# A change to a kernel

A Trainium2 kernel in raw Bass. Each change is traced through the code before it is run; then its result is given, and at the end why.

## The inputs

From the reference program:

~~~python
D_MODEL = 1024
BATCH = 1
SEQ = 2048
DEPTH = 2
CHUNK = 64
D_MIX = D_MODEL
HEAD_DIM = 64
ATT_WIDTH = D_MIX // 2
ATT_HEADS = ATT_WIDTH // HEAD_DIM
ATT_KV_HEADS = ATT_HEADS // 4
ATT_GROUP = ATT_HEADS // ATT_KV_HEADS
KV_WIDTH = ATT_KV_HEADS * HEAD_DIM
WINDOW = 128
WINDOW_CHUNKS = WINDOW // CHUNK
POOL_WIDTH = D_MIX // 4
POOL_WINDOWS = (2, 4, 8, 16)
POOL_GROUPS = len(POOL_WINDOWS)
POOL_GROUP_DIM = POOL_WIDTH // POOL_GROUPS
RET_WIDTH = D_MIX // 4
RET_HEADS = RET_WIDTH // HEAD_DIM
ROPE_BASE = 10000.0
IN_SIZES = (ATT_WIDTH, KV_WIDTH, KV_WIDTH, POOL_WIDTH, RET_WIDTH, RET_WIDTH, RET_WIDTH, RET_WIDTH)
D_IN = sum(IN_SIZES)
IN_SPLITS = [int(s) for s in np.cumsum(IN_SIZES)[:-1]]
N_EXPERTS = 32
N_EXPERT_GROUPS = 8
EXPERTS_PER_GROUP = N_EXPERTS // N_EXPERT_GROUPS
TOP_K = 2
D_EXPERT = D_MODEL // 2
EPS = 1e-6
kernel_name = "hybrid_swa_pool_retention_grouped_moe"
_drawn_inputs = setup_inputs
def setup_inputs(seed: int = 0) -> dict:
    key = jax.random.key(seed)
    ks = jax.random.split(key, 16)
    f32 = jnp.float32
    n = lambda k, shape, sc: jax.random.normal(k, shape, f32) * sc
    return {
        "x": n(ks[0], (BATCH, SEQ, D_MODEL), 1.0),
        "norm_mix": 1.0 + n(ks[1], (DEPTH, D_MODEL), 0.1),
        "w_in": n(ks[2], (DEPTH, D_MODEL, D_IN), D_MODEL ** -0.5),
        "q_norm": 1.0 + n(ks[3], (DEPTH, HEAD_DIM), 0.1),
        "k_norm": 1.0 + n(ks[4], (DEPTH, HEAD_DIM), 0.1),
        "sinks": n(ks[5], (DEPTH, ATT_HEADS), 0.5),
        "pool_w": n(ks[6], (DEPTH, POOL_GROUPS, POOL_GROUP_DIM, POOL_GROUP_DIM), POOL_GROUP_DIM ** -0.5),
        "pool_scale": 1.0 + n(ks[7], (DEPTH, POOL_WIDTH), 0.1),
        "w_out": n(ks[8], (DEPTH, D_MIX, D_MODEL), 0.5 * D_MIX ** -0.5),
        "norm_ffn": 1.0 + n(ks[9], (DEPTH, D_MODEL), 0.1),
        "router_w": n(ks[10], (D_MODEL, N_EXPERTS), D_MODEL ** -0.5),
        "router_b": n(ks[11], (N_EXPERTS,), 0.01),
        "w_gate": n(ks[12], (DEPTH, N_EXPERTS, D_MODEL, D_EXPERT), D_MODEL ** -0.5),
        "w_up": n(ks[13], (DEPTH, N_EXPERTS, D_MODEL, D_EXPERT), D_MODEL ** -0.5),
        "w_down": n(ks[14], (DEPTH, N_EXPERTS, D_EXPERT, D_MODEL), 0.5 * D_EXPERT ** -0.5),
    }
def setup_inputs(seed=0):
    import zlib
    import numpy as np
    out = dict(_drawn_inputs(seed))
    spreads = {}
    factors = {'sinks': 6.636}
    for name, (base, spread) in spreads.items():
        noise = np.random.default_rng([zlib.crc32(name.encode()), seed]).standard_normal(out[name].shape)
        drawn = base * np.exp(spread * noise) if base else spread * noise
        out[name] = __import__('jax').numpy.asarray(drawn.astype(out[name].dtype))
    for name, factor in factors.items():
        out[name] = (out[name] * factor).astype(out[name].dtype)
    return out
~~~

## The kernel

This version passes the check below. Parts that the changes do not touch are left out, as marked.

~~~python
from contextlib import ExitStack
import numpy as np
import concourse.bass as bass
from concourse import mybir
P = 128
SEQ, D, DEPTH = 2048, 1024, 2
TILES = SEQ // P
DC = D // P
DIN = 2048
HD = 64
QW, KVW, UW, RW = 512, 128, 256, 256
Q0, K0, V0 = 0, QW, QW + KVW
U0 = V0 + KVW
RQ0 = U0 + UW
RV0, RG0 = RQ0 + 2 * RW, RQ0 + 3 * RW
NE, DE = 32, 512
FC = DE // P
NT = 168
WIDTHS = (NT,) * 6 + (160,) * 2 + (155,) * 2 + (150,) * 3 + (140,) * 3 + (135,) * 8 + (P,) * 8
# ... lines 20 to 23 left out
REST = WIDTHS[0] - P
GMAX = max(GROUPS)
PIECE = D // 4
ROUNDS = -(-SEQ // NT)
STRIDE = ROUNDS * NT
PADS = 512
# ... lines 30 to 36 stand in the diff
U32 = mybir.dt.uint32
ALU = mybir.AluOpType
ACT = mybir.ActivationFunctionType
# ... lines 40 to 47 stand in the diff
    _at += _n
NCONST = _at
def constant_arrays():
    c = np.zeros((P, NCONST), np.float64)
    def put(name, a):
        at, n = CONSTS[name]
        c[:, at:at + n] = np.asarray(a, np.float64).reshape(P, n)
    i, j = np.arange(P)[:, None], np.arange(P)[None, :]
    put("ident", i == j)
# ... lines 57 to 71 stand in the diff
        g[h % 2, :, h // 2] = gamma[h] ** P
    put("fold", i % 32 == np.arange(32)[None, :])
    put("gamma", g)
    put("rev8", np.tile(8 - np.arange(8), (P, 1)))
    put("slot0", np.tile(STRIDE * np.arange(NE), (P, 1)))
    put("thr", np.tile(np.arange(ROUNDS), (P, 1)))
    put("keys", np.tile(32 - np.arange(32) + FIRST * 32 * (np.arange(32) == 0), (P, 1)))
    put("place32", np.tile(np.arange(32), (P, 1)))
    put("per_width", np.tile(1.0 / np.array(WIDTHS), (P, 1)))
    put("offset", np.tile((1.015 + FIRST * (np.arange(32) == 0)) / np.array(WIDTHS), (P, 1)))
    put("token", i)
    put("ahead", np.tile((np.arange(4)[None, :] < np.arange(4)[:, None]).reshape(1, 16), (P, 1)))
    put("quarter", np.tile(i // 32, (1, GMAX)))
    put("spare", 4 * (SEQ + PADS // 2 + 32 * np.arange(GMAX)[None, :] + i % 32))
    freq = (1.0 / (10000.0 ** (np.arange(32) / 32.0)).astype(np.float32)).astype(np.float32)
    ang = (np.arange(SEQ, dtype=np.float32)[:, None] * freq[None, :]).astype(np.float64)
    at = (np.arange(SEQ) % P + 1)[:, None]
    scale = np.concatenate([gamma[None] ** at, gamma[None] ** -at * HD ** -0.5], 1)
    rot = np.stack([np.cos(ang), np.sin(ang)], 1)[:, :, None, :] * scale[:, None, :, None]
    pads = np.zeros((NE * STRIDE, 2), np.int32)
    pads[:, 0] = 4 * (SEQ + np.arange(NE * STRIDE) % (PADS // 2))
    return {"consts": c.astype(np.float32), "rot": rot.reshape(SEQ, 512).astype(np.float32),
            "pads": pads}
def by_quarters(a, axis):
    n = a.ndim - axis - 1
    a = a.reshape(a.shape[:axis] + (4, DC, 32) + a.shape[axis + 1:])
    return a.swapaxes(axis + 1, axis + 2).reshape(a.shape[:axis] + (D,) + a.shape[a.ndim - n:])
def by_chunks(a):
    return a.reshape(a.shape[:-1] + (4, DC, 32)).swapaxes(-3, -2).reshape(a.shape)
def small_parameters(norm_mix, norm_ffn, q_norm, k_norm, sinks, pool_w, pool_scale, router_w, router_b):
    both = lambda a: np.concatenate([a, a], 1)[:, :, None]
    per_chunk = lambda a: a.reshape(DEPTH, -1, P).transpose(0, 2, 1)
    heads = sinks.reshape(DEPTH, 2, 2, 2).transpose(0, 2, 3, 1)
# ... lines 105 to 111 stand in the diff
    return np.ascontiguousarray(np.concatenate(
        [by_quarters(norm_mix, 1).reshape(DEPTH, P, DC), per_chunk(norm_ffn), both(q_norm), both(k_norm), heads, maps,
         per_chunk(pool_scale), router, bias, by_quarters(norm_ffn, 1).reshape(DEPTH, P, DC)], 2))
def program(nc, x, small, w_in, w_out, w_gate, w_up, w_down, consts_d, rot_d, pads_d, out):
# ... lines 116 to 118 left out
    with ExitStack() as ctx:
        def sb(name, cols, dt=F32):
            return ctx.enter_context(nc.sbuf_tensor(name, [P, cols], dt))
        def sem(name):
            return ctx.enter_context(nc.semaphore(name))
        bank = [ctx.enter_context(nc.psum_tensor(f"bank{i}", [P, 512], F32)) for i in range(8)]
        bA, bB, bC, bD, bE, bF, bIP0, bIP1 = bank
        bIP = [bIP0, bIP1]
        cst = sb("cst", NCONST)
        def const(name, p0=0, p1=P):
# ... lines 129 to 137 stand in the diff
        wexp = wts[:, :].rearrange("p (b g n) -> p b g n", b=2, g=3)
        par = sb("par", 2 * DC + 2 + 8 + 256 + 2 + 256 + 32 + DC)
        gmix8, gffn = par[:, 0:8], par[:, 8:16]
        qg, kg, sink = par[:, 16:17], par[:, 17:18], par[:, 18:26]
        pw = par[:, 26:282].rearrange("p (j e) -> p j e", j=2)
        pscale = par[:, 282:284]
        rw = par[:, 284:540].rearrange("p (d e) -> p d e", d=DC)
# ... lines 145 to 155 left out
        rf = [stat[:, 62 + k:63 + k] for k in range(2)]
# ... lines 157 to 160 left out
        def part(phase, n):
            at = used[phase]
            used[phase] = at + n
            assert used[phase] <= ARENA, used
            return arena[:, at:at + n]
        xf, xq = part("mix", D), part("mix", D)
        xr = [part("mix", D) for _ in range(2)]
        xT, hT = (part("mix", D).rearrange("p (d n) -> p d n", d=DC) for _ in range(2))
        proj = [part("mix", DIN) for _ in range(2)]
        h2n, h2T = part("mix", D), part("mix", D).rearrange("p (d n) -> p d n", d=DC)
        sq, qn, kn = part("mix", 640), part("mix", 512), part("mix", 256)
        rivals = sq[:, 0:256].rearrange("p (g j k) -> p g j k", g=8, j=4)
        keys, hot_keys, ranks, count = sq[:, 0:32], sq[:, 32:96], sq[:, 96:98], sq[:, 98:102]
        rk = part("mix", 512)
        rtmp = part("mix", 1024).rearrange("p (n h d) -> p n h d", n=4, h=8)
        rt = [part("mix", 512).rearrange("p (n h d) -> p n h d", n=2, h=8) for _ in range(2)]
        qT = part("mix", 512).rearrange("p (g c j n) -> p g c j n", g=2, c=2, j=2)
        kTr = part("mix", 512).rearrange("p (g c r n) -> p g c r n", g=2, c=2, r=2)
        rT = part("mix", 512).rearrange("p (j n) -> p j n", j=4)
# ... lines 180 to 189 stand in the diff
        yc = part("mix", 256)
        squares = part("mix", 512).bitcast(mybir.dt.bfloat16)
        eg, sg = part("mix", 256), part("mix", 256)
        mixT = part("mix", D).rearrange("p (d n) -> p d n", d=DC)
        es, sc, bi, losses = (part("mix", 32) for _ in range(4))
        r32, oh1, oh2, pick, slots, junk = (part("mix", 32) for _ in range(6))
        g2, g2n = part("mix", 16).rearrange("p (g k) -> p g k", g=8), part("mix", 16).rearrange("p (g k) -> p g k", g=8)
        g8 = [part("mix", 8) for _ in range(6)]
        slotf = part("mix", 2)
        sloti = [sb(f"sloti{b}", 2, I32) for b in range(2)]
        pay = [sb(f"pay{b}", 4, I32) for b in range(2)]
        xg, ysb = ([part("moe", GMAX * PIECE) for _ in range(2)] for _ in range(2))
        xT_all = [part("moe", DC * 32 * GMAX) for _ in range(2)]
        sgm_all, hTm_all = (part("moe", FC * NT) for _ in range(2))
        rows0 = [xg[0][:, 0:D], ysb[0][0:REST, 0:D]]
        piece = part("moe", NE * GMAX).bitcast(I32).rearrange("p (i g) -> p i g", i=NE)
        consts_full, pad_rows = sem("consts_full"), sem("pad_rows")
        par_full, wout_full = sem("par_full"), sem("wout_full")
        win_full = [sem(f"win_full{n}") for n in range(4)]
        xr_full, rt_full = ([sem(f"{n}_full{b}") for b in range(2)] for n in ("xr", "rt"))
        xf_full, xq_full, xq_turned = sem("xf_full"), sem("xq_full"), sem("xq_turned")
        x_stored, h_stored, table_clear = sem("x_stored"), sem("h_stored"), sem("table_clear")
        w_full = [[sem(f"w_full{g}{b}") for b in range(2)] for g in range(3)]
        tab_full = [sem(f"tab_full{j}") for j in range(4)]
        slots_written, added = sem("slots_written"), sem("added")
        gathered = [sem(f"gathered{b}") for b in range(2)]
        tab0_in, tabq_in, rows0_in = sem("tab0_in"), sem("tabq_in"), [sem(f"rows0_in{k}") for k in range(2)]
        pe_rows0, xT_part = sem("pe_rows0"), sem("xT_part")
        sumsq_f, rf_ready, hT_ready = sem("sumsq_f"), sem("rf_ready"), sem("hT_ready")
        proj_psum, proj_ready = sem("proj_psum"), sem("proj_ready")
        qk_ready, rope_ready, pe_qkrT = sem("qk_ready"), sem("rope_ready"), sem("pe_qkrT")
        qkT_ready, rT_ready, pe_scores = sem("qkT_ready"), sem("rT_ready"), sem("pe_scores")
        neg_max, exp_done, probs_ready = sem("neg_max"), sem("exp_done"), sem("probs_ready")
# ... lines 223 to 229 stand in the diff
        pe_parts, h2T_half, r2_ready, sumsq_2, h2n_ready = sem("pe_parts"), sem("h2T_half"), sem("r2_ready"), sem("sumsq_2"), sem("h2n_ready")
        parts_read, exp_router, picks_ready, pe_rank = sem("parts_read"), sem("exp_router"), sem("picks_ready"), sem("pe_rank")
        rank_read = sem("rank_read")
        slots_ready = sem("slots_ready")
        passed = sem("passed")
        slots_free = sem("slots_free")
        rounds_ready, keys_ready, pe_order = sem("rounds_ready"), sem("keys_ready"), sem("pe_order")
        gu_done, down_done = sem("gu_done"), sem("down_done")
        x_turned, xT_ready = sem("x_turned"), sem("xT_ready")
        y_turned, y_scaled = sem("y_turned"), sem("y_scaled")
        silu_done, hid_ready = sem("silu_done"), sem("hid_ready")
        x_adds = sem("x_adds")
# ... lines 242 to 250 left out
        def windows(tile, at, n, stride, w):
            g = -(-w // 32)
            step = w // g
            first = tile[:, at:at + 32]
# ... lines 255 to 261 left out
        def wait_alone(e, s, value):
            e.wait_ge(s, value)
            e.sem_inc(passed, 1)
# ... lines 265 to 289 left out
        def _(e):
# ... lines 291 to 293 left out
            with e.Fori(0, DEPTH) as l:
                h0 = e.snap(halves)
                def load_x(dst, full, t):
                    with e.If(l == 0):
                        e.dma_start(dst, x[rows(t), :]).then_inc(full, 16)
                    with e.Else():
                        e.dma_start(dst, out[rows(t), :]).then_inc(full, 16)
# ... lines 301 to 325 left out
                def rest():
                    e.dma_start(win[:, 3], w_in[bass.ds(l, 1), :, 1536:2048].rearrange(
                        "o (p d) c -> p (o d) c", p=P)).then_inc(win_full[3], 16)
                    e.dma_start(wout[:, :, :], w_out[bass.ds(l, 1)].rearrange(
                        "o (d p) c -> p (o d) c", p=P)).then_inc(wout_full, 16)
# ... lines 331 to 337 left out
                def step(s, b, front, back, tail):
# ... lines 339 to 345 left out
                    if front:
                        if tail:
                            wait_alone(e, rope_ready, t0 - 1)
# ... lines 349 to 414 left out
            e.wait_ge(pad_rows, PADS // P * 32)
        @block.gpsimd
        def _(e):
# ... lines 418 to 424 stand in the diff
            e.memset(tab, 0)
            e.memset(tab0, 0)
            e.tensor_copy(quarter[:, :], const("quarter"))
            e.drain()
            e.tensor_copy(tab[:, :, :, 0], const("spare").unsqueeze(1).to_broadcast([P, NE, GMAX]))
# ... lines 430 to 434 left out
            with e.Fori(0, DEPTH) as l:
                def step(s, b, front, back, tail):
                    t0 = l * TILES + s
                    o = 1 - b
                    if back:
# ... lines 440 to 443 left out
                    if front:
                        wait_alone(e, proj_ready, t0 * 4 + 3)
                        wait_alone(e, rt_full[b], half_count(l, s, b))
                        src = proj[b][:, RQ0:RQ0 + 512].rearrange("p (h k d) -> p h k d", h=8, k=2)
                        dst = rk.rearrange("p (h k d) -> p h k d", h=8, k=2)
                        cos, sin = rt[b][:, 0], rt[b][:, 1]
                        if back:
                            wait_alone(e, pe_ykv, t0)
                        e.tensor_tensor(rtmp[:, 0], src[:, :, 0], cos, ALU.mult)
                        e.tensor_tensor(rtmp[:, 1], src[:, :, 1], sin, ALU.mult)
                        e.tensor_tensor(rtmp[:, 2], src[:, :, 0], sin, ALU.mult)
                        e.tensor_tensor(rtmp[:, 3], src[:, :, 1], cos, ALU.mult)
# ... lines 456 to 469 stand in the diff
                    if tail:
                        wait_alone(e, slots_ready, t0 - 1)
                        for k in range(2):
                            e.indirect_dma_start(
                                table, bass.IndirectOffsetOnAxis(ap=sloti[b][:, k:k + 1].bitcast(U32), axis=0),
                                pay[b][:, 2 * k:2 * k + 2], None).then_inc(slots_written, 16)
                        wait_alone(e, slots_written, (t0 - 1) * 32)
                        e.nop().then_inc(slots_free, 1)
# ... lines 478 to 482 left out
                with e.Fori(0, R):
# ... lines 484 to 488 left out
                    def gather_rows(turn):
# ... lines 490 to 492 left out
                        for k, n in enumerate((P, REST)):
                            e.indirect_dma_start(rows0[k], None, hrows, bass.IndirectOffsetOnAxis(
                                ap=row0[0:n, k:k + 1].bitcast(U32), axis=0)).then_inc(rows0_in[k], 16)
                    def gather(i, b, w):
# ... lines 497 to 503 left out
                        for g in range(GATHERS[i]):
                            e.indirect_dma_start(xg[b][:, g * PIECE:(g + 1) * PIECE], None, hpieces, bass.IndirectOffsetOnAxis(
                                ap=piece[:, i, g:g + 1].bitcast(U32), axis=0)).then_inc(gathered[b], 16)
                    def add(i, b, w):
# ... lines 508 to 510 left out
                        for g in range(GROUPS[i]):
                            wait_alone(e, y_scaled, turn * TURN_GROUPS + groups_to(i) + g + 1)
                            e.indirect_dma_start(opieces, bass.IndirectOffsetOnAxis(
                                ap=piece[:, i, g:g + 1].bitcast(U32), axis=0), ysb[b][:, g * PIECE:(g + 1) * PIECE], None,
                                compute_op=ALU.add).then_inc(added, 16)
                        wait_alone(e, added, (turn * TURN_GROUPS + groups_to(i + 1)) * 16)
                        e.nop().then_inc(x_adds, 1)
                    def expert(i, half, b, w):
                        gather(i, b, w)
                        if i >= 2:
                            add(i - 2, b, WIDTHS[i - 2])
                    experts(expert)
                    for i in (NE - 2, NE - 1):
                        add(i, i % 2, WIDTHS[i])
# ... lines 525 to 527 left out
        def _(e):
# ... lines 529 to 532 left out
            a = nc.scalar.activation
            with e.Fori(0, DEPTH) as l:
                e.wait_ge(par_full, (l + 1) * 16)
                def sumsq_front(s, b):
# ... lines 537 to 542 stand in the diff
                    if back:
                        e.wait_ge(pe_qkrT, t0)
                        for g in range(2):
                            a(qT[:, g].rearrange("p c j n -> p j c n"),
                              bC[:, 256 * g:256 * g + 256].rearrange("p (j c n) -> p j c n", j=2, c=2), ACT.Copy, scale=qgs[:, 0:1])
                        a(kTr[:, :, :, o], bD[:, 0:256].rearrange("p (g c n) -> p g c n", g=2, c=2), ACT.Copy,
                          scale=kg).then_inc(qkT_ready, 1)
                        e.wait_ge(proj_ready, t0 * 4)
                        a(eg, proj[o][:, RG0:RG0 + RW], ACT.Exp, scale=-1.0).then_inc(exp_gate, 1)
                    if front:
                        if has_next(s):
                            e.wait_ge(rf_ready, t0 + 1)
                            sumsq_front(s + 1, o)
# ... lines 556 to 561 stand in the diff
                            for g in range(4):
                                n = 4 * k + g
                                a(pr[:, k, g], (bC, bD)[k][:, g * P:(g + 1) * P], ACT.Exp, bias=stat[:, 16 + n:17 + n],
                                  scale=1.0, accum_out=stat[:, 24 + n:25 + n])
# ... lines 566 to 572 stand in the diff
                            a(h2T[:, 4:8], bB[:, :].rearrange("p (d n) -> p d n", d=4), ACT.Copy).then_inc(h2T_half, 1)
                        e.wait_ge(pe_parts, t0 - 1)
                        a(logits4, bA[:, 0:P], ACT.Copy).then_inc(parts_read, 1)
                        e.wait_ge(r2_ready, t0 - 1)
                        e.wait_ge(pe_router, t0 - 1)
                        a(es, bA[:, 256:288], ACT.Exp, scale=stat[:, 1:2]).then_inc(exp_router, 1)
                    if back:
                        e.wait_ge(pe_ykv, t0)
                        for k in range(2):
# ... lines 582 to 587 stand in the diff
                        e.wait_ge(pe_pT, t0)
# ... lines 589 to 598 stand in the diff
                    if back:
                        e.wait_ge(pe_pv, t0)
                        a(mixT[:, 0:4].rearrange("p j n -> p (j n)"), bF[:, :], ACT.Copy).then_inc(attn_ready, 1)
# ... lines 602 to 605 left out
                with e.Fori(0, R):
# ... lines 607 to 610 left out
                    for d in range(4, DC):
                        a(xT_at(0, w0)[:, d, 0:P], bB[:, (d - 4) * P:(d - 3) * P], ACT.Copy, scale=gffn8[:, d:d + 1])
                    e.drain().then_inc(xT_part, 1)
                    def y_scale(i, b):
# ... lines 615 to 617 left out
                        for g in range(GROUPS[i]):
                            y = ysb[b][:, g * PIECE:(g + 1) * PIECE]
                            a(y, y, ACT.Copy, scale=tab[:, i, g, 1:2].bitcast(F32)).then_inc(y_scaled, 1)
# ... lines 621 to 635 left out
        def _(e):
            v = nc.vector
            e.nop().then_inc(rank_read, 1)
            e.nop().then_inc(slots_free, 2)
            e.nop().then_inc(gu_done, 4)
            e.nop().then_inc(down_done, 2)
            e.nop().then_inc(y_turned, 1)
# ... lines 643 to 646 left out
            def rstd(dst, src, n):
                w = dst.shape[1]
                val, y, t = newton[:, 0:w], newton[:, 16:16 + w], newton[:, 32:32 + w]
                v.tensor_scalar(val, src, 1.0 / n, EPS, ALU.mult, ALU.add)
# ... lines 651 to 653 left out
                v.tensor_scalar(y.bitcast(I32), t.bitcast(I32), -1.0, float(0x5f3759df), ALU.mult, ALU.add)
                e.drain()
                for k in range(3):
# ... lines 657 to 660 left out
                    v.scalar_tensor_tensor(out=dst if k == 2 else y, in0=t, scalar=1.5, in1=y, op0=ALU.add, op1=ALU.mult)
                    e.drain()
            def bc(ap, shape):
                return ap.to_broadcast(shape)
# ... lines 665 to 675 stand in the diff
                e.drain()
                def xT_of(s):
                    e.wait_ge(xq_full, (l * TILES + s + 1) * 64)
                    v.transpose(xT.rearrange("p d (g n) -> p g d n", g=4), xq)
                    e.drain().then_inc(xq_turned, 1)
                def hT_of(s):
                    v.tensor_tensor(hT, xT, bc(gmix8.unsqueeze(2), [P, DC, P]), ALU.mult).then_inc(hT_ready, 1)
# ... lines 683 to 686 left out
                def norm_2(s, o):
# ... lines 688 to 691 left out
                    if isinstance(s, int) and s == 1:
# ... lines 693 to 696 left out
                def step(s, b, front, back, tail):
# ... lines 698 to 729 left out
                    if back:
                        e.wait_ge(exp_gate, t0)
                        v.tensor_scalar(eg, eg, 1.0, None, ALU.add)
# ... lines 733 to 735 left out
                        v.tensor_tensor(sg, eg, proj[o][:, RG0:RG0 + RW], ALU.mult).then_inc(silu_ready, 1)
                        e.wait_ge(exp_done, t0)
                        v.tensor_tensor(stat[:, 24:32], stat[:, 24:32], stat[:, 40:48], ALU.add)
# ... lines 739 to 741 left out
                        v.tensor_tensor(pr.rearrange("p a g n -> p (a g) n"), pr.rearrange("p a g n -> p (a g) n"),
                                        bc(stat[:, 24:32].unsqueeze(2), [P, 8, P]), ALU.mult).then_inc(probs_ready, 1)
                    if front and has_next(s):
                        norm_front(l, s + 1, o)
                        xT_of(s + 1)
# ... lines 747 to 753 stand in the diff
                        v.tensor_reduce(stat[:, 48:52], ysq.rearrange("p a j e -> p (a j) e"), X, ALU.add)
                        e.drain()
                        rstd(stat[:, 48:52], stat[:, 48:52], HD)
                        for k in range(2):
                            v.tensor_tensor(z[:, k], (bE, bF)[k][:, 256:384].rearrange("p (h e) -> p h e", h=2),
                                            bc(stat[:, 48 + 2 * k:50 + 2 * k].unsqueeze(2), [P, 2, HD]), ALU.mult)
                        e.drain().then_inc(z_ready, 1)
                    if tail:
                        route(l, s, b)
                    if back:
                        e.wait_ge(pe_ycT, t0)
                        v.tensor_copy(mixT[:, 6:8].rearrange("p j n -> p (j n)"), bE[:, 0:256]).then_inc(ycT_ready, 1)
                    if front:
                        e.wait_ge(proj_ready, t0 * 4 + 2)
                        v.tensor_tensor(sq, proj[b][:, 0:640], proj[b][:, 0:640], ALU.mult)
                        e.drain()
                        v.tensor_reduce(stat[:, 52:62], sq.rearrange("p (h d) -> p h d", h=10), X, ALU.add)
# ... lines 771 to 782 left out
                    if back:
                        for k in range(2):
# ... lines 785 to 787 left out
                            cols = slice(512 * k, 512 * k + 512)
                            v.tensor_tensor(xr[o][:, cols], xr[o][:, cols], bIP[k][:, :], ALU.add).then_inc(x_new, 1)
# ... lines 790 to 900 left out
                with e.Fori(0, R):
                    h = e.snap(halves)
                    turn = e.snap(turns)
                    def x_in(i, n, b, w):
# ... lines 905 to 913 left out
                        e.nop().then_inc(x_turned, 1)
                        v.tensor_tensor(xT, xT, bc(gffn8.unsqueeze(2), [P, DC, w]), ALU.mult).then_inc(xT_ready, 1)
# ... lines 916 to 929 left out
                    v.tensor_tensor(xT0[:, :, P:], bF[:, 0:DC * REST].rearrange("p (d n) -> p d n", d=DC),
                                    bc(gffn8.unsqueeze(2), [P, DC, REST]), ALU.mult).then_inc(xT_ready, 1)
# ... lines 932 to 951 left out
        def _(e):
# ... lines 953 to 956 left out
            mm = nc.tensor.matmul
            def tr(dst, src, m=P):
                return nc.tensor.transpose(dst, src, ident[0:m, 0:m])
            e.wait_ge(consts_full, 16)
            with e.Fori(0, DEPTH) as l:
                e.wait_ge(y_turned, e.snap(halves) * 2 + 1)
                e.wait_ge(par_full, (l + 1) * 16)
                def step(s, b, front, back, tail):
                    t0 = l * TILES + s
                    o = 1 - b
                    first = isinstance(s, int) and s == 1
                    def chunk(n, part=(0, DC)):
                        if not front:
                            return
                        if part[0] == 0:
                            if n == 0:
                                e.wait_ge(hT_ready, t0 + 1)
                            e.wait_ge(win_full[n], (l + 1) * 16)
                            if n < 2 and tail:
# ... lines 976 to 983 stand in the diff
                        return (bE, bF)[a][:, 256 + 64 * j:320 + 64 * j]
                    def rank(t0):
                        e.wait_ge(picks_ready, t0 - 1)
                        mm(bE[:, 384:416], before, pick, start=True, stop=True)
# ... lines 988 to 994 stand in the diff
                            e.wait_ge(ycT_ready, t0 - 1)
                        if tail:
                            e.wait_ge(rank_read, t0 - 1)
# ... lines 998 to 1000 left out
                        for g in range(2):
                            tr(bD[:, g * P:(g + 1) * P], kn[:, g * P:(g + 1) * P])
                        e.wait_ge(rope_ready, t0)
# ... lines 1004 to 1010 stand in the diff
                            for c in range(2):
                                for a in range(2):
                                    ph = slice(64 * a, 64 * a + 64)
                                    q = qT[ph, g, c].rearrange("p j n -> p (j n)")
                                    at = (2 * g + c) * P
                                    dst = (bC, bD)[a]
                                    if c == 0:
                                        f = kTr[ph, g].rearrange("p c r n -> p (c r) n")
                                        keys = f[:, o:4 - o:3 - 2 * o]
                                    else:
                                        keys = kTr[ph, g, :, o]
                                    mm(dst[:, at:at + P].rearrange("p (c n) -> p c n", c=2), q, keys, start=True, stop=True)
                        if not first:
# ... lines 1024 to 1026 left out
                        for j in range(2):
                            for a in range(2):
                                ph = slice(64 * a, 64 * a + 64)
                                mm((bE, bF)[a][:, j * P:(j + 1) * P], rT[ph, 2 + j], rT[ph, j], start=True, stop=True)
                        for j in range(2):
                            for a in range(2):
                                ph = slice(64 * a, 64 * a + 64)
                                i = mm(y_at(a, j), rT[ph, j], state[o][ph, j], start=False, stop=False, skip_group_check=True)
                        i.then_inc(pe_scores, 1)
                    if tail:
                        e.wait_ge(x_new, (t0 - 1) * 2)
                        for d in range(DC):
# ... lines 1039 to 1044 stand in the diff
                            e.wait_ge(h2T_half, l + 1)
                        for d in range(DC):
                            i = mm(bA[32 * (d % 4):32 * (d % 4) + 32, 0:P], rw[:, d], h2T[:, d], start=(d < 4), stop=(d >= 4))
                        i.then_inc(pe_parts, 1)
                    chunk(2, (0, 4))
                    if tail:
# ... lines 1051 to 1074 stand in the diff
                                hh = 2 * j + a
                                i = mm(y_at(a, j), iT[:, hh], rv[:, 64 * hh:64 * hh + 64], start=False, stop=True, skip_group_check=True)
                        i.then_inc(pe_ykv, 1)
                    chunk(2, (4, DC))
                    if back:
                        e.wait_ge(probs_ready, t0)
                        for a in range(2):
# ... lines 1082 to 1091 stand in the diff
                        e.wait_ge(vw_ready, t0)
                        e.wait_ge(z_ready, t0)
                        for g in range(2):
                            for c in range(2):
                                for a in range(2):
                                    ph = slice(64 * a, 64 * a + 64)
                                    val = (v0w[o] if c == 0 else proj[o][:, V0:V0 + KVW])[:, 64 * g:64 * g + 64]
                                    dst = bF[ph, :].rearrange("p (j n) -> p j n", j=4)[:, 2 * g:2 * g + 2, 64 * c:64 * c + 64]
                                    i = mm(dst, val, prT[:, a, 2 * g + c], start=True, stop=True)
# ... lines 1101 to 1104 left out
                        i.then_inc(pe_ycT, 1)
                    chunk(3, (4, DC))
                    if tail and not back:
# ... lines 1108 to 1114 stand in the diff
                            elif k == 0:
                                e.wait_ge(x_new, (t0 - 2) * 2 + 2)
                            for n, d in enumerate((4, 5, 0, 1, 2, 3, 6, 7)):
                                if n == 2 and k == 0:
# ... lines 1119 to 1125 stand in the diff
                steps(e, step)
                e.wait_ge(keys_ready, l + 1)
                mm(bB[:, 0:64], ones, hot_keys[:, :], start=True, stop=True).then_inc(pe_order, 1)
# ... lines 1129 to 1131 left out
                with e.Fori(0, R):
# ... lines 1133 to 1135 left out
                    for k, n in enumerate((P, REST)):
                        wait_alone(e, rows0_in[k], turn * 16 + 16)
                        for d in range(DC):
                            dst = (bA, bB)[d // 4][:, d % 4 * P:d % 4 * P + P] if k == 0 else bF[:, d * REST:(d + 1) * REST]
# ... lines 1140 to 1148 left out
                    def expert(i, half, b, w):
# ... lines 1150 to 1168 left out
                        for f in range(FC):
                            if f != 2:
                                wait_alone(e, hid_ready, n * 3 + (1, 2, 2, 3)[f])
                            for d in range(DC):
                                lhs = wexp[:, b, 2, f * D + d * P:f * D + d * P + P]
                                dst = (bF, bIP0, bIP1)[d // 3][:, (d % 3) * w:(d % 3) * w + w]
# ... lines 1175 to 1187 left out
    arrays.update((name, by_quarters(inputs[name], 2)) for name in ("w_gate", "w_up"))
# ... lines 1189 to 1197 left out
~~~

## The check

Each version is built for the chip and then run in the instruction-level simulator with its race detector on. The run must end, and the outputs must be finite and agree with the reference within bounds. A version can fail by a data race, a semaphore race, a deadlock, NaN or inf, wrong values, a read of memory that it has not written, or a refusal by the build. The simulator fills memory that was never written with NaN and refuses most reads of bytes that still belong to an earlier tile.

## Change 1, to the kernel above

~~~diff
--- before.py
+++ after.py
@@ -30,7 +30,7 @@
 EPS = 1e-6
 BIG = 1e30
 FIRST = 4096
-ARENA = 25016
+ARENA = 26440
 WINDOWS = (2, 4, 8, 16)
 F32 = mybir.dt.float32
 I32 = mybir.dt.int32
@@ -40,8 +40,8 @@
 X = mybir.AxisListType.X
 CONSTS = {}
 _at = 0
-for _name, _n in (("ident", P), ("before", P), ("ones", P), ("causal", P), ("pool_cur", 4 * P),
-                  ("pool_first", 4 * P), ("pool_prev", 4 * P), ("gamma", 2), ("fold", 32), ("rev8", 8),
+for _name, _n in (("ident", P), ("before", P), ("ones", P), ("causal", P),
+                  ("per_window", 2), ("early", 32), ("gamma", 2), ("fold", 32), ("rev8", 8),
                   ("slot0", 32), ("thr", ROUNDS), ("token", 1), ("keys", 32), ("place32", 32),
                   ("per_width", 32), ("offset", 32), ("quarter", GMAX), ("spare", GMAX), ("ahead", 16)):
     CONSTS[_name] = (_at, _n)
@@ -57,15 +57,9 @@
     put("before", i < j)
     put("ones", np.ones((P, P)))
     put("causal", i <= j)
-    cur, first, prev = (np.zeros((P, 4, P)) for _ in range(3))
-    for n, w in enumerate(WINDOWS):
-        band = (j - i >= 0) & (j - i < w)
-        cur[:, n] = band / w - (i == j)
-        first[:, n] = band / np.minimum(j + 1, w) - (i == j)
-        prev[:, n] = (j + P - i < w) / w
-    put("pool_cur", cur)
-    put("pool_first", first)
-    put("pool_prev", prev)
+    window = np.repeat(np.array(WINDOWS).reshape(2, 2).T, 64, axis=0)
+    put("per_window", 1.0 / window)
+    put("early", window[:, :, None] / np.minimum(np.arange(16) + 1, window[:, :, None]))
     gamma = 1.0 - 2.0 ** (-5.0 - np.arange(4))
     g = np.zeros((2, 64, 2))
     for h in range(4):
@@ -105,7 +99,7 @@
     heads = np.broadcast_to(heads[:, :, None, :, :, None], (DEPTH, 2, 64, 2, 2, 2)).reshape(DEPTH, P, 8)
     maps = np.zeros((DEPTH, 2, 64, 2, 2, 64), pool_w.dtype)
     for g in range(4):
-        maps[:, g % 2, :, g // 2, g % 2] = pool_w[:, g]
+        maps[:, g % 2, :, g // 2, g % 2] = pool_w[:, g].swapaxes(1, 2)
     maps = maps.reshape(DEPTH, P, 2 * P)
     router = np.broadcast_to(router_w.reshape(DC, P, NE).transpose(1, 0, 2).reshape(1, P, DC * NE), (DEPTH, P, DC * NE))
     bias = np.broadcast_to(router_b.reshape(1, 1, NE), (DEPTH, P, NE))
@@ -129,9 +123,6 @@
             at, n = CONSTS[name]
             return cst[p0:p1, at:at + n]
         ident, before, ones, causal = (const(n) for n in ("ident", "before", "ones", "causal"))
-        pool_cur = const("pool_cur").rearrange("p (g n) -> p g n", g=4)
-        pool_first = const("pool_first").rearrange("p (g n) -> p g n", g=4)
-        pool_prev = const("pool_prev").rearrange("p (g n) -> p g n", g=4)
         wts = sb("wts", 24576)
         win = wts[:, 0:16384].rearrange("p (n d c) -> p n d c", n=4, d=DC)
         wout = wts[:, 16384:24576].rearrange("p (d c) -> p d c", d=DC)
@@ -180,10 +171,11 @@
         pr = part("mix", 1024).rearrange("p (a g n) -> p a g n", a=2, g=4)
         prT = part("mix", 1024).rearrange("p (a g n) -> p a g n", a=2, g=4)
         v0w = [part("mix", 128) for _ in range(2)]
-        upv = [part("mix", 256) for _ in range(2)]
+        dT = [part("mix", 256).rearrange("p (j n) -> p j n", j=2) for _ in range(2)]
+        raw_uT, uT, sums, sums2 = (part("mix", 2 * (P + n)).rearrange("p (j n) -> p j n", j=2) for n in (0, 16, 16, 16))
+        diag, rfb = [part("mix", P) for _ in range(2)], part("mix", P)
         iT = part("mix", 512).rearrange("p (h n) -> p h n", h=4)
-        dT = part("mix", 256).rearrange("p (j n) -> p j n", j=2)
-        logits4 = dT[:, 0]
+        logits4 = part("mix", P)
         state = [part("mix", 128).rearrange("p (j e) -> p j e", j=2) for _ in range(2)]
         kv = part("mix", 128).rearrange("p (j e) -> p j e", j=2)
         ysq, z = (part("mix", 256).rearrange("p (a j e) -> p a j e", a=2, j=2) for _ in range(2))
@@ -223,7 +215,8 @@
         inner_ready, pe_h2T, h2T_ready, pe_router = sem("inner_ready"), sem("pe_h2T"), sem("h2T_ready"), sem("pe_router")
         pe_ykv, kvd_read, ysq_ready, z_ready = sem("pe_ykv"), sem("kvd_read"), sem("ysq_ready"), sem("z_ready")
         exp_gate, silu_ready, yc_ready = sem("exp_gate"), sem("silu_ready"), sem("yc_ready")
-        pe_pT, pT_ready, pe_lin, pool_ready = sem("pe_pT"), sem("pT_ready"), sem("pe_lin"), sem("pool_ready")
+        pe_pT, pT_ready, maps_ready, pe_fold, fold_ready = sem("pe_pT"), sem("pT_ready"), sem("maps_ready"), sem("pe_fold"), sem("fold_ready")
+        pe_rfb, rfb_ready, pool_ready = sem("pe_rfb"), sem("rfb_ready"), sem("pool_ready")
         pe_ycT, ycT_ready, pe_pv, attn_ready = sem("pe_ycT"), sem("ycT_ready"), sem("pe_pv"), sem("attn_ready")
         vw_ready = sem("vw_ready")
         pe_oproj, x_new = sem("pe_oproj"), sem("x_new")
@@ -418,7 +411,6 @@
             e.memset(h2n, 0.0)
             for k in range(2):
                 e.memset(v0w[k], 0.0)
-                e.memset(upv[k], 0.0)
             e.memset(kTr, 0.0)
             e.drain().then_inc(x_adds, 1)
             e.wait_ge(consts_full, 16)
@@ -456,14 +448,38 @@
                         e.drain()
                         e.tensor_tensor(dst[:, :, 0], rtmp[:, 0], rtmp[:, 1], ALU.subtract)
                         e.tensor_tensor(dst[:, :, 1], rtmp[:, 2], rtmp[:, 3], ALU.add)
-                        e.drain()
-                        e.tensor_copy(upv[b][96:128, :], proj[b][96:128, U0:U0 + UW]).then_inc(rope_ready, 1)
-                        e.drain()
+                        e.drain().then_inc(rope_ready, 1)
                         if back:
                             wait_alone(e, pe_pv, t0)
                         e.tensor_copy(v0w[b][0:64, :], proj[b][0:64, V0:V0 + KVW])
                         e.drain()
                         e.tensor_copy(v0w[o][64:128, :], proj[b][64:128, V0:V0 + KVW]).then_inc(vw_ready, 1)
+                        e.drain()
+                        if isinstance(s, int) and s == 0:
+                            e.memset(uT[:, :, 0:16], 0.0)
+                        else:
+                            e.tensor_copy(uT[:, :, 0:16], uT[:, :, P:P + 16])
+                        e.drain()
+                        wait_alone(e, rfb_ready, t0 + 1)
+                        e.tensor_tensor(uT[:, :, 16:], raw_uT, rfb.unsqueeze(1).to_broadcast([P, 2, P]), ALU.mult)
+                        e.drain()
+                        e.tensor_tensor(sums[:, :, 1:], uT[:, :, 1:], uT[:, :, 0:P + 15], ALU.add)
+                        e.drain()
+                        e.tensor_tensor(sums2[:, :, 3:], sums[:, :, 3:], sums[:, :, 1:P + 14], ALU.add)
+                        e.drain()
+                        e.tensor_tensor(sums[:, 1, 7:], sums2[:, 1, 7:], sums2[:, 1, 3:P + 12], ALU.add)
+                        e.drain()
+                        e.tensor_tensor(sums2[64:128, 1, 15:], sums[64:128, 1, 15:], sums[64:128, 1, 7:P + 8], ALU.add)
+                        e.drain()
+                        for ph, total in ((slice(0, 64), sums), (slice(64, P), sums2)):
+                            if isinstance(s, int) and s == 0:
+                                e.tensor_tensor(total[ph, :, 16:32], total[ph, :, 16:32],
+                                                const("early", ph.start, ph.stop).rearrange("p (j n) -> p j n", j=2), ALU.mult)
+                                e.drain()
+                            e.tensor_tensor(dT[b][ph], total[ph, :, 16:],
+                                            const("per_window", ph.start, ph.stop).unsqueeze(2).to_broadcast([64, 2, P]), ALU.mult)
+                        e.drain()
+                        e.tensor_tensor(dT[b], dT[b], uT[:, :, 16:], ALU.subtract).then_inc(pool_ready, 1)
                         e.drain()
                     if isinstance(s, int) and s == 1:
                         wait_alone(e, table_clear, (l + 1) * 16)
@@ -537,6 +553,11 @@
                     e.wait_ge(xf_full, (l * TILES + s + 1) * 16)
                     a(squares, xf, ACT.Square, accum_out=stat[:, 0:1]).then_inc(sumsq_f, 1)
                 sumsq_front(0, 0)
+                def folded(j):
+                    e.wait_ge(pe_fold, l * 2 + j + 1)
+                    for k in range(2):
+                        a(wout[:, 4 + j, 512 * k:512 * k + 512], (bA, bB)[k][:, :], ACT.Copy)
+                    e.drain().then_inc(fold_ready, 1)
                 def step(s, b, front, back, tail):
                     t0 = l * TILES + s
                     o = 1 - b
@@ -556,6 +577,8 @@
                         e.wait_ge(rf_ready, t0 + 1)
                         e.wait_ge(proj_psum, t0 * 4 + 1)
                         a(proj[b][:, 0:512], bIP0[:, :], ACT.Copy, scale=rf[b]).then_inc(proj_ready, 1)
+                        if isinstance(s, int) and s == 1:
+                            folded(0)
                     if back:
                         e.wait_ge(neg_max, t0)
                         for k in range(2):
@@ -566,7 +589,12 @@
                         a(stat[:, 40:48], stat[:, 32:40], ACT.Exp).then_inc(exp_done, 1)
                     if front:
                         e.wait_ge(proj_psum, t0 * 4 + 2)
-                        a(proj[b][:, 512:1024], bIP1[:, :], ACT.Copy, scale=rf[b]).then_inc(proj_ready, 1)
+                        if not isinstance(s, int) or s > 0:
+                            e.wait_ge(pool_ready, t0)
+                        a(raw_uT.rearrange("p j n -> p (j n)"), bIP1[:, 256:512], ACT.Copy)
+                        a(proj[b][:, 512:768], bIP1[:, 0:256], ACT.Copy, scale=rf[b]).then_inc(proj_ready, 1)
+                        if isinstance(s, int) and s == 1:
+                            folded(1)
                     if tail:
                         if not (front or back):
                             e.wait_ge(pe_h2T, t0 - 1)
@@ -582,6 +610,8 @@
                             a(ysq[:, k], (bE, bF)[k][:, 256:384].rearrange("p (h e) -> p h e", h=2), ACT.Square)
                         e.drain().then_inc(ysq_ready, 1)
                     if front:
+                        e.wait_ge(pe_rfb, t0 + 1)
+                        a(rfb, bB[:, 256:384], ACT.Copy).then_inc(rfb_ready, 1)
                         e.wait_ge(proj_psum, t0 * 4 + 3)
                         a(proj[b][:, 1024:1536], bIP0[:, :], ACT.Copy, scale=rf[b]).then_inc(proj_ready, 1)
                     if back:
@@ -589,10 +619,6 @@
                         for k in range(2):
                             a(prT[:, k].rearrange("p g n -> p (g n)"), (bC, bD)[k][:, :], ACT.Copy)
                         e.drain().then_inc(pT_ready, 1)
-                        e.wait_ge(pe_lin, t0)
-                        for j in range(2):
-                            a(mixT[:, 4 + j], bB[:, j * P:(j + 1) * P], ACT.Copy, scale=pscale[:, j:j + 1])
-                        e.drain().then_inc(pool_ready, 1)
                     if front:
                         e.wait_ge(proj_psum, t0 * 4 + 4)
                         a(proj[b][:, 1536:2048], bIP1[:, :], ACT.Copy, scale=rf[b]).then_inc(proj_ready, 1)
@@ -665,11 +691,12 @@
             def norm_front(l, s, b):
                 e.wait_ge(sumsq_f, l * TILES + s + 1)
                 rstd(rf[b], stat[:, 0:1], D)
-                e.nop().then_inc(rf_ready, 1)
+                v.tensor_scalar(diag[b], ident, rf[b], None, ALU.mult).then_inc(rf_ready, 1)
             e.wait_ge(consts_full, 16)
             with e.Fori(0, DEPTH) as l:
                 e.wait_ge(par_full, (l + 1) * 16)
                 v.tensor_tensor(rw, rw, bc(gffn.unsqueeze(2), [P, DC, NE]), ALU.mult)
+                v.tensor_tensor(pw, pw, bc(pscale.unsqueeze(2), [P, 2, P]), ALU.mult).then_inc(maps_ready, 1)
                 v.tensor_scalar(qgs[:, :], qg, HD ** -0.5, None, ALU.mult)
                 v.tensor_copy(base[:, :], const("slot0"))
                 v.memset(state[0], 0.0)
@@ -747,7 +774,6 @@
                     if back:
                         e.wait_ge(pe_ykv, t0)
                         v.tensor_tensor(kv, bB[:, 0:128].rearrange("p (j e) -> p j e", j=2), state[o], ALU.add)
-                        v.tensor_copy(dT, bB[:, 256:512].rearrange("p (j n) -> p j n", j=2))
                         e.drain().then_inc(kvd_read, 1)
                         v.tensor_tensor(state[b], kv, bc(const("gamma").unsqueeze(2), [P, 2, HD]), ALU.mult)
                         e.wait_ge(ysq_ready, t0)
@@ -976,8 +1002,16 @@
                                 e.wait_ge(x_new, (t0 - 2) * 2 + n + 1)
                             if n >= 2 or first:
                                 e.wait_ge(proj_ready, t0 * 4 + n - 1)
-                        for d in range(*part):
-                            i = mm(bIP[n % 2][:, :], hT[:, d], win[:, n, d], start=(d == 0), stop=(d == DC - 1))
+                        if n == 1:
+                            for d in range(DC):
+                                mm(bIP1[:, 0:256], hT[:, d], win[:, 1, d, 0:256], start=(d == 0), stop=(d == DC - 1),
+                                   skip_group_check=True)
+                                for j in range(2):
+                                    i = mm(bIP1[:, 256 + P * j:384 + P * j], win[:, 1, d, 256 + P * j:384 + P * j], hT[:, d],
+                                           start=False, stop=(d == DC - 1), skip_group_check=True)
+                        else:
+                            for d in range(*part):
+                                i = mm(bIP[n % 2][:, :], hT[:, d], win[:, n, d], start=(d == 0), stop=(d == DC - 1))
                         if part[1] == DC:
                             i.then_inc(proj_psum, 1)
                     def y_at(a, j):
@@ -988,7 +1022,7 @@
                         mm(bE[:, 416:448], ones, pick, start=True, stop=True).then_inc(pe_rank, 1)
                     if not front:
                         e.wait_ge(rank_read, t0 - 1)
-                        e.wait_ge(pool_ready, t0 - 1)
+                        e.wait_ge(kvd_read, t0 - 1)
                     if back:
                         if not first:
                             e.wait_ge(pT_ready, t0 - 1)
@@ -1004,7 +1038,17 @@
                         for j in range(4):
                             i = tr(bE[:, j * P:(j + 1) * P], rk[:, j * P:(j + 1) * P])
                         i.then_inc(pe_qkrT, 1)
+                    def fold(j):
+                        e.wait_ge(wout_full, (l + 1) * 16)
+                        e.wait_ge(maps_ready, l + 1)
+                        if j > 0:
+                            e.wait_ge(fold_ready, l * 2 + j)
+                        for k in range(2):
+                            i = mm((bA, bB)[k][:, :], pw[:, j], wout[:, 4 + j, 512 * k:512 * k + 512], start=True, stop=True)
+                        i.then_inc(pe_fold, 1)
                     chunk(0)
+                    if first:
+                        fold(0)
                     if back:
                         e.wait_ge(qkT_ready, t0)
                         for g in range(2):
@@ -1039,6 +1083,8 @@
                             i = tr((bA, bB)[d // 4][:, (d % 4) * P:(d % 4) * P + P], xr[b][:, d * P:(d + 1) * P])
                         i.then_inc(pe_h2T, 1)
                     chunk(1)
+                    if first:
+                        fold(1)
                     if tail:
                         e.wait_ge(h2T_ready, t0 - 1)
                         if not (front or back):
@@ -1051,24 +1097,17 @@
                         e.wait_ge(parts_read, t0 - 1)
                         mm(bA[:, 256:288], logits4, const("fold"), start=True, stop=True).then_inc(pe_router, 1)
                     if back:
-                        u = proj[o][:, U0:U0 + UW]
+                        if first:
+                            e.wait_ge(fold_ready, l * 2 + 2)
                         rv = proj[o][:, RV0:RV0 + RW]
                         for h in range(4):
                             ph = slice(64 * (h % 2), 64 * (h % 2) + 64)
                             mm(bB[ph, 64 * (h // 2):64 * (h // 2) + 64], rk[:, 256 + 64 * h:320 + 64 * h],
                                rv[:, 64 * h:64 * h + 64], start=True, stop=True)
-                        for j in range(2):
-                            for last in ((False,) if first else (False, True)):
-                                for g in (2 * j, 2 * j + 1):
-                                    ph = slice(64 * (g % 2), 64 * (g % 2) + 64)
-                                    dst = bB[ph, 256 + P * j:256 + P * j + P]
-                                    cols = slice(64 * g, 64 * g + 64)
-                                    if first:
-                                        mm(dst, u[:, cols], pool_first[:, g], start=True, stop=True)
-                                    elif not last:
-                                        mm(dst, u[:, cols], pool_cur[:, g], start=True, stop=False)
-                                    else:
-                                        mm(dst, upv[b][:, cols], pool_prev[:, g], start=False, stop=True)
+                    if front:
+                        e.wait_ge(rf_ready, t0 + 1)
+                        mm(bB[:, 256:384], ones, diag[b], start=True, stop=True).then_inc(pe_rfb, 1)
+                    if back:
                         e.wait_ge(inner_ready, t0)
                         for a in range(2):
                             for j in range(2):
@@ -1082,10 +1121,6 @@
                             for g in range(4):
                                 i = tr((bC, bD)[a][:, g * P:(g + 1) * P], pr[:, a, g])
                         i.then_inc(pe_pT, 1)
-                        wait_alone(e, kvd_read, t0)
-                        for j in range(2):
-                            i = mm(bB[:, P * j:P * j + P], pw[:, j], dT[:, j], start=True, stop=True)
-                        i.then_inc(pe_lin, 1)
                     chunk(3, (0, 4))
                     if back:
                         e.wait_ge(pT_ready, t0)
@@ -1108,7 +1143,7 @@
                         rank(t0)
                     if back:
                         e.wait_ge(wout_full, (l + 1) * 16)
-                        e.wait_ge(pool_ready, t0)
+                        wait_alone(e, pool_ready, t0)
                         for k in range(2):
                             if front:
                                 e.wait_ge(proj_ready, t0 * 4 + 3 + k)
@@ -1119,7 +1154,7 @@
                                     e.wait_ge(attn_ready, t0)
                                 if n == 6 and k == 0:
                                     e.wait_ge(ycT_ready, t0)
-                                i = mm(bIP[k][:, :], mixT[:, d], wout[:, d, 512 * k:512 * k + 512], start=(n == 0), stop=(n == DC - 1))
+                                i = mm(bIP[k][:, :], dT[o][:, d - 4] if d in (4, 5) else mixT[:, d], wout[:, d, 512 * k:512 * k + 512], start=(n == 0), stop=(n == DC - 1))
                             i.then_inc(pe_oproj, 1)
                             if k == 0 and tail:
                                 rank(t0)
~~~

### Trace

1. The hunks, in order.
 - ARENA rises from 25016 to 26440. The pool constants are replaced by `per_window` and `early`, and `maps` is transposed.
 - `upv` goes. `dT` becomes two buffers; `raw_uT`, `uT`, `sums`, `sums2`, `diag`, `rfb` and a separate `logits4` come in.
 - `pe_lin` goes; `maps_ready`, `pe_fold`, `fold_ready`, `pe_rfb`, `rfb_ready` are new.
 - GpSimd computes the window sums into `dT[b]` and increments `pool_ready`.
 - ScalarE gets `folded(j)`, `raw_uT` and `rfb`, and loses the pool copy. VectorE gets `diag[b]` and the scaling of `pw`.
 - TensorE splits chunk 1 inside bIP1, folds pw into wout through bA/bB, and broadcasts rf through bB[:,256:384]. The output projection reads `dT[o]`.

2. Space. Removed columns: upv 512 and dT 256, together 768. Added: dT 512, raw_uT 256, three of 288 = 864, diag 256, rfb 128, logits4 128, together 2144. The net is 1376, below the 1424 that ARENA gains. The constants lose 1536 columns and gain 34, so total SBUF falls by 78 columns. This closes.

3. Is the algebra of the fold right? `maps[:, g%2, :, g//2, g%2] = pool_w[:, g].swapaxes(1, 2)` puts output feature e on partitions and input d on columns. `pw * pscale.unsqueeze(2)` scales partition e of chunk j by feature 128j+p. The matmul with lhsT `pw[:, j]` gives sum over e of pool_w[d,e]·scale[e]·wout[e,c], for chunks 4 and 5, the pool rows. The result replaces `wout[:, 4 + j]`, and `dT[o][:, d - 4]` meets it. The values agree with the old path.

4. Window sums, run by hand. uT columns 16..143 hold tokens 0..127; columns 0..15 are the previous tile's columns 128..143, or zero at s=0. sums is valid from column 1 and sums2 from 3. sums[:,1] from 7 holds eight terms; sums2[64:128,1] from 15 holds sixteen. Lengths: P+15, P+13, P+9, P+1, each matching. Do the halves get the right window? `np.array(WINDOWS).reshape(2, 2).T` gives 2,8 below partition 64 and 4,16 above. Low uses sums, high uses sums2. Right. `early` times `per_window` gives 1/min(n+1,w). Column 0 of sums is never written, but no slice reads it. Each dependent GpSimd pair has a drain between.

5. Chunk 1 in bIP1. At d=0 the start=True matmul covers 0:256 and, by the Trainium skill's PSUM page, clears the bits of the whole bank. The two j matmuls with start=False then overwrite 256:384 and 384:512 and accumulate afterwards. No later start=True falls in the group, so it closes. win columns 256..511 of n=1 are U0=768..1023. The unwritten proj columns 768:1024 lose their printed readers: `upv` and `u` are both removed.

6. rfb. `ones` times `diag[b]` gives rf[n] in every row, so `raw_uT * rfb` is the scaled u. diag is written by the tensor_scalar that carries `rf_ready`, after rstd's drain; PE waits `rf_ready, t0 + 1`. Can VectorE overwrite diag[o] in step s while PE still reads tile s-1's? norm_front in step s follows the wait `exp_done, t0`, and ScalarE issues that exp after step s-1's `pe_rfb` wait. Ordered. At s=0 of layer 1, diag lies in the arena shared with the experts; `sumsq_f` follows `xf_full`, whose load guards are left out, but xf itself lies in the same arena phase and needs the same guard.

7. Buffer reuse. raw_uT in step s is rewritten after `pool_ready, t0`, which GpSimd posts at the end of step s-1 (count t0-1+1). rfb follows the same wait in program order. dT[b] in step s was read by the projection in step s-1; GpSimd waits `pe_pv, t0`, an inc PE makes later, and the TensorE page states that matmuls complete in order. uT is touched by GpSimd alone. At step 1 of layer 0, t0=1: pool_ready reaches 1 at the end of GpSimd step 0, whose only new need is rfb_ready 1 from ScalarE step 0. No cycle appears.

8. Fold ordering. PE step 1: chunk 0 waits `proj_ready, t0*4-1`, which is (t0-1)*4+3, so ScalarE has read step 0's rfb from bB. fold(0) writes bA and bB; ScalarE copies, drains, fold_ready = 2l+1. fold(1) waits for that. ScalarE's folded(1) needs pe_fold 2l+2. kv into bB waits `fold_ready, l*2 + 2` when first. Scores are issued before chunk 1, so ScalarE's `neg_max` wait can be met between the folds. This closes. The projection comes later on PE and sees the folded wout.

9. Waits removed with pe_lin. Next writers of bB are the tail transposes or kv of the next step. VectorE's kv read is followed by `z_ready`, for which PE waits before pv, and rfb's read precedes proj_ready t0*4+3, awaited at projection k=0. With no front, PE waits `kvd_read, t0 - 1`. Closed.

10. Could ScalarE and VectorE meet in bank bB? VectorE reads bB[:,0:128] after pe_ykv; ScalarE reads bB[:,256:384] after ysq and pe_rfb. Nothing orders these two reads. The skill's PSUM page says even read against read in one bank × quadrant raises a collision on silicon. Formerly the pool copy waited on pe_lin, behind kvd_read. No byte is written there by either side, so memory contents cannot race; whether the check counts two reads is not shown. PE itself writes rfb before pe_ykv, so PE against VectorE is ordered.

11. Weighing. Values, counts, reuse and space close. The one open place is step 10: two unordered reads of different columns of bB, possible only on some schedules. The riskiest new write access, rewriting raw_uT and rfb under GpSimd, is closed by `e.wait_ge(pool_ready, t0)`. The forecast is a pass, with a bank conflict as the leading alternative.

Verdict before the run: it passes the check (chance of passing: 66 in 100).

### Result

The version failed with a data race.

~~~text
PsumBankConflict: PSUM bank conflict (core 0): Activation READ(bank1) and the earlier DVE READ(bank1) both use PSUM bank 1, partitions 0-31, and nothing orders them: the earlier instruction is DVE instruction #84 and engine Activation is only synchronized with DVE instructions through #63.
Prior Instruction I-6441 : DVE TensorTensor wait:S[pe_ykv]>=R[DVE_tmp_6268] out=[dt.float32@arena_set+23008:[[26440, 128], [1, 128]]] in=[dt.float32@bank1_set:[[512, 128], [1, 128]], dt.float32@arena_set+22752:[[26440, 128], [1, 128]]] op=AluOpType.add 
Current Instruction I-5234 : ACT Activation wait:S[pe_rfb]>=R[Activation_tmp_5151] out=[dt.float32@arena_set+21984:[[26440, 128], [1, 128]]] in=[dt.float32@bank1_set+256:[[512, 128], [1, 128]], 0, 1, 0] func=ActivationFunctionType.Copy  update:S[rfb_ready]++1
~~~

## Trying a fix

Step 10 found this: bank1 is bB; DVE I-6441 reads columns 0:128 into `kv`, and Activation I-5234 reads 256:384 into `rfb`. A repair can order them: ScalarE can wait on the existing `kvd_read` at `t0`, which also holds at steps without `back`.

~~~diff
--- before.py
+++ after.py
@@ -611,4 +611,5 @@
                         e.drain().then_inc(ysq_ready, 1)
                     if front:
+                        e.wait_ge(kvd_read, t0)
                         e.wait_ge(pe_rfb, t0 + 1)
                         a(rfb, bB[:, 256:384], ACT.Copy).then_inc(rfb_ready, 1)
~~~

`kvd_read` rises once per `back` step, so it reaches `t0` in that step; at step 0 it already stands there. VectorE posts it before waiting for `ysq_ready`, and ScalarE posts `ysq_ready` before the new wait, so no cycle shows. The next `kv` read follows TensorE's wait for the projection copy behind `rfb`. No space is added. The remaining risk is a later fault that the conflict hid, perhaps in left-out lines around the fold. Chance of passing: 80 in 100.

The patched version passed the check.

The pass confirms that ScalarE's `rfb` copy behind `kvd_read` satisfies the check; the patched version was not run on a chip. This cures the fault: the two bank reads now have an order, and every line of the change stays. It gives up the overlap of that copy with VectorE's `kv` add. Another place, not tried, would be TensorE: the broadcast matmul moved behind `pe_ykv` and a wait for `kvd_read`.

## Why change 1 failed

The rule is the checker's: two engines may not use one PSUM bank in the same 32-partition quadrant unordered, even when both only read. Before the change `wait_alone(e, kvd_read, t0)` ahead of `pe_lin` supplied the order. A chip could be harmed: the Trainium skill's PSUM page reports ScalarE read with VectorE read, disjoint columns included, as `PSUM_COLLISION` with mostly wrong data. Whether these two overlap in time was not run.

The trace in hindsight. Step 10 found the exact pair, but step 11 weighed it too lightly. Step 10 left open whether the check counts two reads; the run shows that it does. Step 11 called the pair "possible only on some schedules"; the checker asks whether an order exists, and `e.wait_ge(pe_rfb, t0 + 1)` and `e.wait_ge(pe_ykv, t0)` give none.

A recount agrees with the numbers of steps 2 and 4: 2144 - 768 = 1376 columns against 1424, a total change of 1424 - 1502 = -78, and window lengths P+15, P+13, P+9 and P+1.

To carry over. When a change makes two of TensorE, ScalarE and VectorE use one PSUM bank in a common 32-partition quadrant, or removes a wait that ordered two such uses, look for a semaphore chain between them. Disjoint columns and the absence of a write do not excuse the pair; different banks or different quadrants do.
